# A change to a kernel

A Trainium2 kernel in Tile for eight cores. Each change is traced through the code before it is run; then its result is given, and at the end why.

## The inputs

From the reference program:

~~~python
D_MODEL = 1024
BATCH = 1
SEQ = 1024
DEPTH = 2
N_EVEN = (DEPTH + 1) // 2
N_ODD = DEPTH // 2
POOL_WIDTH = D_MODEL // 2
POOL_WINDOWS = (2, 4, 8, 16)
POOL_GROUPS = len(POOL_WINDOWS)
POOL_GROUP_DIM = POOL_WIDTH // POOL_GROUPS
DIFF_WIDTH = D_MODEL // 2
DIFF_HEAD_DIM = 64
DIFF_HEADS = DIFF_WIDTH // (2 * DIFF_HEAD_DIM)
EVEN_INNER = POOL_WIDTH + DIFF_WIDTH
EVEN_IN_COLS = POOL_WIDTH + 3 * DIFF_WIDTH + EVEN_INNER
EVEN_SPLITS = (POOL_WIDTH, POOL_WIDTH + DIFF_WIDTH, POOL_WIDTH + 2 * DIFF_WIDTH, POOL_WIDTH + 3 * DIFF_WIDTH)
ATTN_BLOCK = 128
RET_HEADS = 8
RET_KEY_DIM = D_MODEL // RET_HEADS
RET_VAL_DIM = D_MODEL // RET_HEADS
RET_QK = RET_HEADS * RET_KEY_DIM
RET_INNER = RET_HEADS * RET_VAL_DIM
RET_IN_COLS = 2 * RET_QK + 2 * RET_INNER
RET_SPLITS = (RET_QK, 2 * RET_QK, 2 * RET_QK + RET_INNER)
RET_CHUNK = 128
EPS = 1e-6
kernel_name = "hybrid_pool_diffattn_retention_gated"
_drawn_inputs = setup_float32
def setup_float32(seed: int = 0) -> dict:
    key = jax.random.key(0)
    ks = jax.random.split(key, 24)
    f32 = jnp.float32
    nrm = lambda k, shape, scale: jax.random.normal(k, shape, f32) * scale
    E, O = N_EVEN, N_ODD
    return {
        "x": jax.random.normal(ks[0], (BATCH, SEQ, D_MODEL), f32),
        "even_ln": 1.0 + nrm(ks[1], (E, D_MODEL), 0.05),
        "even_w_in": nrm(ks[2], (E, D_MODEL, EVEN_IN_COLS), D_MODEL ** -0.5),
        "even_pool_w": nrm(ks[3], (E, POOL_GROUPS, POOL_GROUP_DIM, POOL_GROUP_DIM), POOL_GROUP_DIM ** -0.5),
        "even_pool_scale": 1.0 + nrm(ks[4], (E, POOL_WIDTH), 0.1),
        "even_q_gain": 1.0 + nrm(ks[5], (E, DIFF_HEAD_DIM), 0.05),
        "even_k_gain": 1.0 + nrm(ks[6], (E, DIFF_HEAD_DIM), 0.05),
        "even_lam_q1": nrm(ks[7], (E, DIFF_HEAD_DIM), 0.1),
        "even_lam_k1": nrm(ks[8], (E, DIFF_HEAD_DIM), 0.1),
        "even_lam_q2": nrm(ks[9], (E, DIFF_HEAD_DIM), 0.1),
        "even_lam_k2": nrm(ks[10], (E, DIFF_HEAD_DIM), 0.1),
        "even_head_gain": 1.0 + nrm(ks[11], (E, 2 * DIFF_HEAD_DIM), 0.05),
        "even_w_out": nrm(ks[12], (E, EVEN_INNER, D_MODEL), EVEN_INNER ** -0.5),
        "odd_ln": 1.0 + nrm(ks[13], (O, D_MODEL), 0.05),
        "odd_w_in": nrm(ks[14], (O, D_MODEL, RET_IN_COLS), D_MODEL ** -0.5),
        "odd_norm_g": 1.0 + nrm(ks[15], (O, RET_INNER), 0.05),
        "odd_norm_b": nrm(ks[16], (O, RET_INNER), 0.02),
        "odd_w_out": nrm(ks[17], (O, RET_INNER, D_MODEL), RET_INNER ** -0.5),
    }
def setup_float32(seed=0):
    import zlib
    import numpy as np
    out = dict(_drawn_inputs(seed))
    spreads = {}
    factors = {'even_q_gain': 3.042,
     'even_k_gain': 2.947,
     'even_lam_k1': 33.104,
     'even_lam_q2': 8.0,
     'even_lam_k2': 31.451,
     'even_head_gain': 2.743,
     'odd_norm_b': 6.076,
     'even_lam_q1': 8.0,
     'odd_norm_g': 2.935}
    for name, (base, spread) in spreads.items():
        noise = np.random.default_rng([zlib.crc32(name.encode()), seed]).standard_normal(out[name].shape)
        drawn = base * np.exp(spread * noise) if base else spread * noise
        out[name] = __import__('jax').numpy.asarray(drawn.astype(out[name].dtype))
    for name, factor in factors.items():
        out[name] = (out[name] * factor).astype(out[name].dtype)
    return out
def setup_inputs():
    return {k: jnp.asarray(v).astype(jnp.bfloat16) for k, v in setup_float32(0).items()}
~~~

## The kernel

This version passes the check below. Parts that the changes do not touch are left out, as marked.

~~~python
import math
import numpy as np
import ml_dtypes
from concourse import mybir
import concourse.bass as bass
from concourse.replica_groups import get_dma_mask_from_physical, logical_to_physical_core_id
from concourse.libnrt import PhysicalAddress
AF = mybir.ActivationFunctionType
ALU = mybir.AluOpType
AX = mybir.AxisListType
BF = mybir.dt.bfloat16
F32 = mybir.dt.float32
HF = mybir.dt.float16
G8 = [list(range(8))]
EPS = 1e-6
NA = 69
WIN = 4
LAM_INIT = 0.8 - 0.6 * math.exp(-0.3 * 0)
def input_shard_spec():
    return {"x": (None, ("core_a", "core_b", "hbm"), None)}
def _consts():
    bf = ml_dtypes.bfloat16
    i = np.arange(128)
    ident = np.eye(128)
# ... lines 25 to 54 left out
def kernel(tc, ins, outs):
    nc = tc.nc
    V, A, P, T, S = nc.vector, nc.scalar, nc.gpsimd, nc.tensor, nc.sync
# ... lines 58 to 64 left out
    w_in = ins["even_w_in"][0]
    out = outs[0][0]
    def bc(ap, shape):
        return ap.broadcast_to(shape)
    def tt(eng, o, a, b, op=ALU.mult):
        return eng.tensor_tensor(o, a, b, op)
    import contextlib
    with contextlib.ExitStack() as es:
        cp = es.enter_context(tc.sbuf_pool(name="const", bufs=1))
        wp = es.enter_context(tc.sbuf_pool(name="work", bufs=2))
# ... lines 75 to 77 left out
        def psA(shape, dt=F32):
            return pp.tile(shape, dt, tag="A", bufs=3, name="psA")
        def psS(shape, dt=F32):
            return pp.tile(shape, dt, tag="S", bufs=2, name="psS")
        def psM(shape, dt=F32):
            return pp.tile(shape, dt, tag="M", bufs=1, name="psM")
        def psO(shape, dt=F32):
            return pp.tile(shape, dt, tag="O", bufs=2, name="psO")
        mp = contextlib.ExitStack()
        ET = mybir.EngineType
# ... lines 88 to 90 left out
        l0 = l0s.enter_context(tc.sbuf_pool(name="l0", bufs=1))
        A.preload_act_table_set("natural_log_exp_and_others")
        chain = []
        win = [WIN]
        def dep(a, b, kind=mybir.DependencyClass.Sync):
            tc.add_manual_dep(a.ins, b.ins.name, mybir.DependencyInfo(kind, mybir.DependencyReason.DATA), reason="order")
        def cd(out, in_, after=None):
            d = S.dma_start(out=out, in_=in_)
            if after is not None:
                dep(d, after)
            elif len(chain) >= win[0]:
                dep(d, chain[-win[0]])
            chain.append(d)
            return d
        xo = cp.tile([128, 1024], BF, name="xo")
        cst = cp.tile([128, 512], BF, name="cst")
        pft = cp.tile([128, 24], F32, name="pft")
        vecs = cp.tile([32, 128], BF, name="vecs")
        vec2 = cp.tile([32, 128], BF, name="vec2")
        ones_b = cp.tile([128, 128], BF, name="ones_b")
# ... lines 111 to 114 left out
        A.dma_start(out=cst[:, 0:128], in_=cst_d[:, 0:128])
        A.dma_start(out=vecs[0:8, :], in_=ins["even_ln"][0].rearrange("(k p) -> k p", p=128))
        def wt(name):
            return l0.tile([128, 8, 512], BF, tag="w", bufs=2, name=name)
        def ldw(t, src, c0, n, k0, kn, s0=None, after=None):
            s0 = c0 if s0 is None else s0
            cd(t[:, k0:k0 + kn, c0:c0 + n], src[k0 * 128:(k0 + kn) * 128, s0:s0 + n].rearrange("(k p) c -> p k c", p=128), after)
        pw = cp.tile([128, 4, 128], BF, name="pw")
        lamt = l0.tile([128, 4, 64], BF, name="lamt")
        qkT = l0.tile([NA, 8, 2, 128], HF, name="qkT")
        cor_t = l0.tile([128, 4, 16], F32, name="cor_t")
        small = [
# ... lines 127 to 133 left out
            (cst[:, 128:512], cst_d[:, 128:512]),
            (qkT[64:69, :, :, :].rearrange("p b q t -> p (b q t)"), aug_d[bass.ds(pid, 1)].rearrange("a p c -> (a p) c")),
            (pft[:], pf_d[bass.ds(pid, 1)].rearrange("a p c -> (a p) c")),
            (cor_t[:].rearrange("p g t -> p (g t)"), cor_d[bass.ds(pid, 1)].rearrange("a p c -> (a p) c")),
            (pw[:], ins["even_pool_w"][0].rearrange("g c d -> c g d")),
        ] + [(lamt[:, j, :], ins[n][0:1, :].broadcast_to([128, 64]))
             for j, n in enumerate(("even_lam_q1", "even_lam_k1", "even_lam_q2", "even_lam_k2"))]
        wk, wq, wu, wv = wt("wk"), wt("wq"), wt("wu"), wt("wv")
        for t, s0 in ((wk, 1024), (wq, 512), (wu, 0), (wv, 1536)):
            for k in range(0, 4 if t is wv else 8, 2):
                ldw(t, w_in, 0, 512, k, 2, s0)
                if (t is not wk or k >= 2) and len(small) > 5:
                    for o, i_ in small[:1]:
                        S.dma_start(out=o, in_=i_)
                    del small[:1]
        ident = cst[:, 0:128]
        maskq = cst[:, 128:256]
        maskk = cst[:, 256:384]
        m01 = cst[:, 384:512]
        identh = cp.tile([128, 128], HF, name="identh")
        epst = cp.tile([128, 1], F32, name="epst")
        V.memset(epst[:], EPS)
        nmx = l0.tile([128, 8, 66], HF, name="nmx")
        P.memset(nmx[:], 0.0)
        vsend = l0.tile([128, 8, 130], HF, name="vsend")
        P.memset(vsend[:, :, 128:130], 1.0)
        vaug = l0.tile([128, 8, 130], HF, name="vaug")
        qks = l0.tile([64, 8, 2, 128], HF, name="qks")
        wps = psS([128, 128])
        osend = l0.tile([128, 8, 128], BF, name="osend")
        orc = l0.tile([128, 8, 128], BF, name="orc")
        kvr = cp.tile([128, 8, 128], BF, name="kvr")
        stb = cp.tile([128, 8, 128], BF, name="stb")
        hth = l0.tile([128, 8, 16], HF, name="hth")
        hTh = l0.tile([128, 9, 128], HF, name="hTh")
        halo_t = l0.tile([128, 128], HF, name="halo_t")
        P.memset(hTh[:, 0, :], 0.0)
        cc = coll.enter_context(tc.collective(
            replica_groups=G8, sems=6,
            shared_outs=[qkT[0:64, :, :, :], vaug[:], hTh[:, 1:9, :], orc[:], kvr[:], stb[:]]))
        for _ in range(29):
            T.matmul(wps[:], ones_b[:], ones_b[:], start=True, stop=True)
        junk = cp.tile([128, 640], BF, name="junk")
        junk2 = cp.tile([128, 512], BF, name="junk2")
        sso = cp.tile([128, 2], F32, name="sso")
# ... lines 179 to 181 left out
        r_own = cp.tile([128, 1], F32, name="r_own")
        lno = cp.tile([128, 1], F32, name="lno")
        A.activation(lno[:], sso[:, 0:1], AF.Ln, scale=1.0 / 1024, bias=sso[:, 1:2])
        A.activation(r_own[:], lno[:], AF.Exp, scale=-0.5)
        diag = l0.tile([128, 128], HF, name="diag")
# ... lines 187 to 189 left out
        for _ in range(6):
            T.matmul(wps[:], ones_b[:], ones_b[:], start=True, stop=True)
        vcol = cp.tile([128, 32], F32, name="vcol")
        V.tensor_copy(vcol[:], vps[:])
        V.tensor_copy(identh[:], ident)
        hTx = l0.tile([128, 8, 144], HF, name="hTx")
# ... lines 196 to 198 left out
        for (k0, k1), hp in zip(hb, hps):
# ... lines 200 to 206 left out
        hg = cp.tile([128, 1], F32, name="hg")
        vcol2 = cp.tile([128, 32], F32, name="vcol2")
        gcol = cp.tile([64, 1], F32, name="gcol")
        def vec2T():
            vps2 = psM([128, 32], BF)
            T.transpose(vps2[:], vec2[:], ident[0:32, 0:32])
            V.tensor_copy(vcol2[:], vps2[:])
            V.tensor_scalar(gcol[:], vcol2[0:64, 29:30], vcol2[0:64, 30:31], 0.125, ALU.mult, ALU.mult)
            V.tensor_scalar(hg[:], vcol2[:, 12:13], 1.0 - LAM_INIT, None, ALU.mult)
        def proj0(w, ps=None, k0=0, k1=8):
            ps = psO([128, 512]) if ps is None else ps
            for k in range(k0, k1):
                T.matmul(ps[:], hTx[:, k, 16:144], w[:, k, :], start=k == 0, stop=k == 7)
            return ps
        kn = l0.tile([128, 8, 64], HF, name="kn")
        qn = l0.tile([128, 8, 64], HF, name="qn")
        sqi = []
        def sqred(ps, n):
            sq = wp.tile([128, 512], F32, name="sq" + n)
            s8 = wp.tile([128, 8], F32, name="s8" + n)
            for h in range(2):
                cs, q = slice(h * 256, h * 256 + 256), slice(h * 4, h * 4 + 4)
                sqi.append(A.activation(sq[:, cs], ps[:, cs], AF.Square))
                V.tensor_reduce(s8[:, q], sq[:, cs].rearrange("p (q e) -> p q e", q=4), AX.X, ALU.add)
            return s8
        def rscale(ps, s8, o):
            for h in range(2):
                cs, q = slice(h * 256, h * 256 + 256), slice(h * 4, h * 4 + 4)
                A.activation(s8[:, q], s8[:, q], AF.Ln, scale=1.0 / 64, bias=epst[:])
                A.activation(s8[:, q], s8[:, q], AF.Exp, scale=-0.5)
                tt(V, o[:, q, :], ps[:, cs].rearrange("p (q e) -> p q e", q=4), bc(s8[:, q].unsqueeze(2), [128, 4, 64]))
        def tr64(tq, src, j0, j1):
            for j in range(j0, j1):
                T.transpose(tq[:, j - j0, :], src[:, j, :], identh[:])
        def a2a(i, dst, src):
            return cc.remote_dma_broadcast_einops(dst, src, remote_sem=cc.sems[i], rearrange="R p S c -> S p R c")
        kp = proj0(wk)
# ... lines 244 to 247 left out
        i0 = cc.remote_dma_broadcast_einops(hTh[:, 1:9, :], hth[:].rearrange("p k t -> p (k t)"), remote_sem=cc.sems[0], repeat="R p c -> S p R c")
        cc.wait_inc(cc.sems[0], i0, acquire=[hTh[:, 1:9, :]])
        P.dma_start(out=halo_t[:], in_=hTh[:, bass.ds(pid, 1), :].rearrange("p a c -> p (a c)"))
        qp = proj0(wq)
        tk = psS([64, 8, 128], HF)
        tr64(tk, kn, 0, 8)
        q8 = sqred(qp, "q")
        A.copy(qks[:, 0:4, 1, :], tk[:, 0:4, :])
        vec2T()
        rscale(qp, q8, qn)
        A.copy(qks[:, 4:8, 1, :], tk[:, 4:8, :])
        up = [psA([128, 2, 144]) for _ in range(2)]
        def umm(k0, k1, h):
            c = slice(0, 16) if h else slice(16, 144)
            for k in range(k0, k1):
                for g in (2, 3, 0, 1):
                    T.matmul(up[g // 2][:, g % 2, c], wu[:, k, g * 128:(g + 1) * 128], hTx[:, k, c],
                             start=k == 0 and g % 2 == 0 and not h, stop=k == 7, skip_group_check=True)
        umm(0, 2, 0)
        for _ in range(14):
            T.matmul(wps[:], ones_b[:], ones_b[:], start=True, stop=True)
        tqa, tqb = psS([64, 4, 128], HF), psO([64, 4, 128], HF)
        tr64(tqa, qn, 0, 4)
        tr64(tqb, qn, 4, 8)
        V.tensor_scalar(qks[:, 0:4, 0, :], tqa[:], gcol[:], None, ALU.mult)
        A.activation(qks[:, 4:8, 0, :], tqb[:], AF.Copy, scale=gcol[:])
        i1 = a2a(1, qkT[0:64, :, :, :].rearrange("p r q t -> p r (q t)"), qks[:].rearrange("p r q t -> p r (q t)"))
        qk_sent = cc.last_trigger
        cc.wait_inc(cc.sems[1], i1, acquire=[qkT[0:64, :, :, :]])
        vp = psA([128, 4, 128])
        def vmm(k0, k1):
            for k in range(k0, k1):
                T.matmul(vp[:], hTx[:, k, 16:144], wv[:, k, :], start=k == 0, stop=k == 7)
        umm(2, 8, 0)
        vmm(0, 4)
        P.tensor_copy(hTx[:, :, 0:16], halo_t[:].rearrange("p (k t) -> p k t", k=8))
        umm(0, 8, 1)
        uT = l0.tile([128, 4, 144], F32, name="uT")
        A.copy(uT[:, 2:4, :], up[1][:])
        A.copy(uT[:, 0:2, :], up[0][:])
        mt = psM([128, 4, 128])
        def warm(n):
            for _ in range(n):
                T.matmul(mt[:, 3, :], ones_b[:], ones_b[:], start=True, stop=True)
        def vsend_():
            vs3 = vsend[:].rearrange("p (h m) e -> p h m e", m=2)
            A.copy(vs3[:, :, 0, 0:128], vp[:])
            V.tensor_copy(vs3[:, :, 1, 0:128], vs3[:, :, 0, 0:128])
            i2 = a2a(2, vaug[:], vsend[:])
            cc.wait_inc(cc.sems[2], i2, acquire=[vaug[:]])
        wz = l0.tile([128, 8, 1024], BF, name="wz")
        for k in range(4, 8, 2):
            ldw(wv, w_in, 0, 512, k, 2, 1536, after=qk_sent)
        for o, i_ in small:
            S.dma_start(out=o, in_=i_)
        wo0 = l0.tile([128, 8, 1024], BF, name="wo0")
        w1 = cp.tile([128, 8, 4096], BF, name="w1")
        wo1 = cp.tile([128, 4, 8, 256], BF, name="wo1")
        w_in1 = ins["odd_w_in"][0]
        win[0] = 3
        for k in range(8):
            ldw(wz, w_in, 0, 1024, k, 1, 2048)
        for k in range(8):
            ldw(wo0, ins["even_w_out"][0], 0, 1024, k, 1)
        win[0] = WIN
        for c0 in (2048, 1024):
            for k in range(8):
                ldw(w1, w_in1, c0, 1024, k, 1)
        for c0 in (3072, 3584):
            for k in range(0, 8, 2):
                ldw(w1, w_in1, c0, 512, k, 2)
        for k in range(8):
            ldw(w1, w_in1, 0, 1024, k, 1)
# ... lines 321 to 323 left out
        s2 = l0.tile([128, 4, 144], F32, name="s2")
        s4 = l0.tile([128, 3, 144], F32, name="s4")
        plT = l0.tile([128, 4, 128], HF, name="plT")
        mixT = l0.tile([128, 8, 128], BF, name="mixT")
        sz = l0.tile([128, 8, 128], BF, name="sz")
        tmpf = l0.tile([128, 8, 128], F32, name="tmpf")
        zp = [None, None]
        def zmm(h, k0, k1):
            if zp[h] is None:
                zp[h] = (psA, psS)[h]([128, 4, 128])
            for k in range(k0, k1):
                for a in range(4):
                    c0 = h * 512 + a * 128
                    T.matmul(zp[h][:, a, :], wz[:, k, c0:c0 + 128], hTx[:, k, 16:144],
                             start=k == 0 and a == 0, stop=k == 7, skip_group_check=True)
        add = ALU.add
        def pool_hi():
            tt(P, s2[:, 2:4, 1:144], uT[:, 2:4, 1:144], uT[:, 2:4, 0:143], add)
            tt(P, s4[:, 1:3, 3:144], s2[:, 2:4, 3:144], s2[:, 2:4, 1:142], add)
            tt(P, s2[:, 2:4, 7:144], s4[:, 1:3, 7:144], s4[:, 1:3, 3:140], add)
            tt(P, s4[:, 2, 15:144], s2[:, 3, 15:144], s2[:, 3, 7:136], add)
        def pool_lo():
            tt(P, s2[:, 0:2, 1:144], uT[:, 0:2, 1:144], uT[:, 0:2, 0:143], add)
            tt(P, s4[:, 0, 3:144], s2[:, 1, 3:144], s2[:, 1, 1:142], add)
        sums = (s2[:, 0, :], s4[:, 0, :], s2[:, 2, :], s4[:, 2, :])
        def pool_cor():
            for g in range(4):
                tt(P, sums[g][:, 16:32], sums[g][:, 16:32], cor_t[:, g, :])
        def pool_sub():
            for g in range(4):
                V.scalar_tensor_tensor(plT[:, g, :], sums[g][:, 16:144], 1.0 / (2 << g), uT[:, g, 16:144], ALU.mult, ALU.subtract)
        pz = []
        def pool2():
            ps = psS([128, 4, 128])
            for g in range(4):
                T.matmul(ps[:, g, :], pw[:, g, :], plT[:, g, :], start=True, stop=True)
            pz.append(ps)
        def pool3():
            for g in range(4):
                V.scalar_tensor_tensor(mixT[:, g, :], pz[0][:, g, :], vcol2[:, 8 + g:9 + g], sz[:, g, :], ALU.mult, ALU.mult)
        def chunks(ib):
            n = ib + 1
            return [(0, min(4, n))] + ([(4, n)] if n > 4 else [])
        nms = {}
        def pass1(ib, ci=None):
            cs = chunks(ib)
            if ci is None:
                for c in range(len(cs)):
                    pass1(ib, c)
                return
            k0, k1 = cs[ci]
            w = (k1 - k0) * 128
            sp = psS([128, 512])
            dg = k1 == ib + 1
            T.matmul(sp[:, 0:w], qkT[:, ib, 0, :], qkT[:, k0:k1, 1, :], start=True, stop=not dg)
            if dg:
                T.matmul(sp[:, w - 128:w], ident, maskq, start=False, stop=True)
            if len(cs) == 2:
                if ci == 0:
                    nms[ib] = wp.tile([128, 2], F32, name="nm")
                dst = nms[ib][:, ci:ci + 1]
            else:
                dst = nmx[:, ib, 64:65]
            V.tensor_reduce(dst, sp[:, 0:w], AX.X, ALU.max, negate=True)
            if ci == 1:
                tt(V, nmx[:, ib, 64:65], nms[ib][:, 0:1], nms[ib][:, 1:2], ALU.min)
        mr = [0]
        def mrow(ib):
            j = mr[0] % 3
            mr[0] += 1
            T.matmul(mt[0:65, j, :], nmx[:, ib, 0:65], identh[:], start=True, stop=True)
            A.copy(qkT[64:65, ib, 0, :], mt[64:65, j, :])
        pts = {}
        def pass2(ib):
            for ci, (k0, k1) in enumerate(chunks(ib)):
                w = (k1 - k0) * 128
                sp = psA([128, 512])
                for kb in range(k0, k1):
                    o = (kb - k0) * 128
                    T.matmul(sp[:, o:o + 128], qkT[:, kb, 1, :], qkT[:, ib, 0, :], start=True, stop=kb != ib)
                    if kb == ib:
                        T.matmul(sp[:, o:o + 128], ident, maskk, start=False, stop=True)
                pt = wp.tile([128, 512], BF, name="pt", bufs=8)
                A.activation(pt[:, 0:w], sp[:, 0:w], AF.Exp)
                pts[ib, ci] = pt
        ops = {}
        def pv(ib):
            pr = ib // 2
            if pr not in ops:
                ops[pr] = psO([128, 2, 129])
            for ci, (k0, k1) in enumerate(chunks(ib)):
                for kb in range(k0, k1):
                    o = (kb - k0) * 128
                    T.matmul(ops[pr][:, ib % 2, :], pts[ib, ci][:, o:o + 128], vaug[:, kb, 0:129], start=kb == 0, stop=kb == ib)
        recs = {}
        def rec(pr):
            recs[pr] = wp.tile([128, 2], F32, name="rec")
            V.reciprocal(recs[pr][:], ops[pr][:, :, 128])
        def mul(pr):
            tt(V, osend[:, 2 * pr:2 * pr + 2, :], ops[pr][:, :, 0:128], bc(recs[pr][:].unsqueeze(2), [128, 2, 128]))
        zh = [slice(0, 4), slice(4, 8)]
        def zexp(h):
            A.activation(tmpf[:, zh[h], :], zp[h][:], AF.Exp, scale=-1.0)
        def zmin(h):
            V.tensor_scalar(tmpf[:, zh[h], :], tmpf[:, zh[h], :], 1e18, 1.0, ALU.min, ALU.add)
        def zsig(h):
            A.activation(tmpf[:, zh[h], :], tmpf[:, zh[h], :], AF.Ln)
            A.activation(tmpf[:, zh[h], :], tmpf[:, zh[h], :], AF.Exp, scale=-1.0)
        pass1(3)
        pass1(2)
        pool_hi()
        pool_lo()
        pool_cor()
        warm(4)
        pass1(7, 0)
        mrow(3)
        warm(4)
        pass1(7, 1)
        mrow(2)
        pass2(3)
        pass1(6, 0)
        pass2(2)
        vmm(4, 6)
        pass1(6, 1)
        mrow(7)
        vmm(6, 8)
        vsend_()
        pass1(5, 0)
        pass2(7)
        pass1(5, 1)
        mrow(6)
        pass1(4, 0)
        pass2(6)
        pass1(4, 1)
        mrow(5)
        pv(3)
        pv(2)
        pass1(1)
        rec(1)
        pass2(5)
        pv(7)
        pass1(0)
        mul(1)
        mrow(4)
        pv(6)
        lp = l0.tile([128, 2, 64], F32, name="lp")
        l2 = cp.tile([128, 2], F32, name="l2")
        nlam = cp.tile([128, 1], F32, name="nlam")
        lv = lamt[:].rearrange("p (a b) e -> p a b e", b=2)
        tt(V, lp[:], lv[:, :, 0, :], lv[:, :, 1, :])
        V.tensor_reduce(l2[:], lp[:], AX.X, ALU.add)
        A.activation(l2[:], l2[:], AF.Exp)
        V.scalar_tensor_tensor(nlam[:], l2[:, 1:2], -LAM_INIT, l2[:, 0:1], ALU.add, ALU.subtract)
        rec(3)
        pass2(4)
        mrow(1)
        mrow(0)
        mul(3)
        zmm(0, 0, 3)
        pv(5)
        pass2(1)
        pass2(0)
        zmm(0, 3, 5)
        pv(4)
        rec(2)
        zmm(0, 5, 8)
        zexp(0)
        mul(2)
        pv(1)
        pv(0)
        rec(0)
        mul(0)
        i3 = a2a(3, orc[:], osend[:])
        cc.wait_inc(cc.sems[3], i3, acquire=[orc[:]])
        zmin(0)
        zmm(1, 0, 8)
        zsig(0)
        pool_sub()
        tt(V, sz[:, 0:4, :], tmpf[:, 0:4, :], zp[0][:])
        zexp(1)
        zmin(1)
        pool2()
        zsig(1)
        pool3()
        x1p = [psA([128, 4, 128]) for _ in range(2)]
        def x1mm(h, k0, k1):
            for k in range(k0, k1):
                for a in range(4):
                    T.matmul(x1p[h][:, a, :], wo0[:, k, h * 512 + a * 128:h * 512 + (a + 1) * 128], mixT[:, k, :],
                             start=False, stop=k == 7, skip_group_check=True)
        for h in range(2):
            for a in range(4):
                T.matmul(x1p[h][:, a, :], xo[:, h * 512 + a * 128:h * 512 + (a + 1) * 128], ident, start=a == 0, stop=False, skip_group_check=True)
        x1mm(0, 0, 4)
        x1mm(1, 0, 4)
        warm(8)
        od = l0.tile([128, 4, 128], BF, name="od")
        ov = orc[:].rearrange("p (h m) e -> p h m e", m=2)
        osq = l0.tile([128, 4, 128], BF, name="osq")
        oss = cp.tile([128, 4], F32, name="oss")
        on = l0.tile([128, 4, 128], BF, name="on")
        tpo = [psO([128, 2, 128], BF) for _ in range(2)]
        for h in range(2):
            hs = slice(2 * h, 2 * h + 2)
            V.scalar_tensor_tensor(od[:, hs, :], ov[:, hs, 1, :], nlam[:], ov[:, hs, 0, :], ALU.mult, ALU.add)
            A.activation(osq[:, 2 * h, :], od[:, 2 * h, :], AF.Square, accum_out=oss[:, 2 * h:2 * h + 1])
            V.scalar_tensor_tensor(osq[:, 2 * h + 1, :], od[:, 2 * h + 1, :], 1.0, od[:, 2 * h + 1, :], ALU.mult, ALU.mult,
                                   accum_out=oss[:, 2 * h + 1:2 * h + 2])
            A.activation(oss[:, hs], oss[:, hs], AF.Ln, scale=1.0 / 128, bias=epst[:])
            A.activation(oss[:, hs], oss[:, hs], AF.Exp, scale=-0.5)
        tt(V, sz[:, 4:8, :], tmpf[:, 4:8, :], zp[1][:])
        for k in range(4):
            V.tensor_scalar(on[:, k, :], od[:, k, :], oss[:, k:k + 1], None, ALU.mult)
            T.transpose(tpo[k // 2][:, k % 2, :], on[:, k, :], ident)
        for h in range(2):
            V.scalar_tensor_tensor(mixT[:, 4 + 2 * h:6 + 2 * h, :], tpo[h][:], hg[:], sz[:, 4 + 2 * h:6 + 2 * h, :], ALU.mult, ALU.mult)
        x1b = cp.tile([128, 8, 128], BF, name="x1b")
        h1T = cp.tile([128, 8, 128], BF, name="h1T")
        sq1 = cp.tile([128, 8, 128], BF, name="sq1")
        x1mm(0, 4, 6)
        x1mm(1, 4, 6)
        x1mm(0, 6, 8)
        x1mm(1, 6, 8)
        hsl = [slice(0, 4), slice(4, 8)]
        tt(V, h1T[:, 0:4, :], x1p[0][:], bc(vcol2[:, 0:4].unsqueeze(2), [128, 4, 128]))
        for k in range(4, 8):
            A.activation(h1T[:, k, :], x1p[1][:, k - 4, :], AF.Copy, scale=vcol2[:, k:k + 1])
        V.tensor_copy(x1b[:, 0:4, :], x1p[0][:])
        A.activation(sq1[:, 4:8, :], x1p[1][:], AF.Square)
        A.activation(sq1[:, 0:4, :], x1p[0][:], AF.Square)
        A.copy(x1b[:, 4:8, :], x1p[1][:])
        rall = cp.tile([128, 129], F32, name="rall")
        r1 = rall[:, 128:129]
        r1sq = cp.tile([128, 1], F32, name="r1sq")
        gqk = cp.tile([128, 16], F32, name="gqk")
        def stats1():
            rps = psM([128, 129])
            for k in range(8):
                T.matmul(rps[:, 0:128], ones_b[:], sq1[:, k, :], start=k == 0, stop=k == 7)
            for k in range(8):
                T.matmul(rps[:, 128:129], sq1[:, k, :], ones_b[:, 0:1], start=k == 0, stop=k == 7)
            A.activation(rall[:], rps[:], AF.Ln, scale=1.0 / 1024, bias=epst[:])
            A.activation(r1sq[:], r1, AF.Exp, scale=-1.0)
            A.activation(rall[:], rall[:], AF.Exp, scale=-0.5)
            V.tensor_scalar(gqk[:, 8:16], pft[:, 8:16], r1sq[:], None, ALU.mult)
            V.tensor_scalar(gqk[:, 0:8], pft[:, 0:8], r1, None, ALU.mult)
        l0s.close()
        l1 = es.enter_context(tc.sbuf_pool(name="l1", bufs=1, reuse_waits="tile"))
        kvf = l1.tile([128, 3, 128], F32, name="kvf")
        kvp = l1.tile([128, 8, 128], BF, name="kvp")
        kvs = l1.tile([128, 8, 128], BF, name="kvs")
        vc = l1.tile([128, 8, 128], BF, name="vc")
        kh = l1.tile([128, 8, 128], BF, name="kh")
        qh = l1.tile([128, 8, 128], BF, name="qh")
        mean = l1.tile([128, 8], F32, name="mean")
        khT = l1.tile([128, 8, 128], BF, name="khT")
        qhT = l1.tile([128, 8, 128], BF, name="qhT")
        PT = l1.tile([128, 8, 128], BF, name="PT")
        zs = l1.tile([128, 8, 128], BF, name="zs1")
        tz = l1.tile([128, 8, 128], BF, name="tz")
        te = l1.tile([128, 8, 128], F32, name="te")
        rl = l1.tile([128, 8, 128], F32, name="rl")
        osq1 = l1.tile([128, 8, 128], BF, name="osq1")
        rs = l1.tile([128, 8, 128], BF, name="rs")
        oa = l1.tile([128, 8, 128], BF, name="oa")
        ga = l1.tile([128, 8, 128], BF, name="ga")
        gb = l1.tile([128, 8, 128], BF, name="gb")
        sz1 = l1.tile([128, 8, 128], BF, name="sz1")
        mx1 = l1.tile([128, 8, 128], BF, name="mx1")
        def proj(c0):
            ps = psA([128, 512])
            for k in range(8):
                T.matmul(ps[:], h1T[:, k, :], w1[:, k, c0:c0 + 512], start=k == 0, stop=k == 7)
            return ps
        def vproj(h):
            vp = proj(2048 + h * 512)
            vv = vp[:].rearrange("p (a e) -> p a e", a=4)
            V.tensor_reduce(mean[:, hsl[h]], vv, AX.X, ALU.add)
            V.tensor_scalar(mean[:, hsl[h]], mean[:, hsl[h]], 1.0 / 128, None, ALU.mult)
            tt(V, vc[:, hsl[h], :], vv, bc(mean[:, hsl[h]].unsqueeze(2), [128, 4, 128]), ALU.subtract)
        def kproj(h):
            kp = proj(1024 + h * 512)
            tt(V, kh[:, hsl[h], :], kp[:].rearrange("p (a e) -> p a e", a=4), bc(gqk[:, 8 + h * 4:12 + h * 4].unsqueeze(2), [128, 4, 128]))
        def qproj(h, ps=None, k0=0, k1=8):
            ps = psA([128, 512]) if ps is None else ps
            for k in range(k0, k1):
                T.matmul(ps[:], h1T[:, k, :], w1[:, k, h * 512:h * 512 + 512], start=k == 0, stop=k == 7)
            if k1 == 8:
                tt(V, qh[:, hsl[h], :], ps[:].rearrange("p (a e) -> p a e", a=4), bc(gqk[:, h * 4:h * 4 + 4].unsqueeze(2), [128, 4, 128]))
            return ps
        def kv(h):
            st = psS([128, 4, 128])
            for a in range(4):
                T.matmul(st[:, a, :], kh[:, h * 4 + a, :], vc[:, h * 4 + a, :], start=True, stop=True)
            A.copy(kvs[:, hsl[h], :], st[:])
        def tr(h, src, dst):
            tk = psS([128, 4, 128], BF)
            for a in range(4):
                T.transpose(tk[:, a, :], src[:, h * 4 + a, :], ident)
            A.copy(dst[:, hsl[h], :], tk[:])
        def inner(h):
            sp = psS([128, 4, 128])
            for a in range(4):
                T.matmul(sp[:, a, :], khT[:, h * 4 + a, :], qhT[:, h * 4 + a, :], start=True, stop=True)
            tt(V, PT[:, hsl[h], :], sp[:], bc(m01.unsqueeze(1), [128, 4, 128]))
        def zproj(h, zq=None, k0=0, k1=8):
            zq = psA([128, 4, 128]) if zq is None else zq
            for k in range(k0, k1):
# ... lines 632 to 639 left out
        def zsg(h):
            A.activation(te[:, hsl[h], :], te[:, hsl[h], :], AF.Ln)
            A.activation(tz[:, hsl[h], :], te[:, hsl[h], :], AF.Exp, scale=-1.0)
        ot = {}
        def cross(h):
            op = psO([128, 4, 128])
            for a in range(4):
                hd = h * 4 + a
                T.matmul(op[:, a, :], vc[:, hd, :], PT[:, hd, :], start=True, stop=False)
                T.matmul(op[:, a, :], stb[:, hd, :], qhT[:, hd, :], start=False, stop=True)
            ot[h] = op
        def gates(h):
            hs = hsl[h]
            tt(V, sz1[:, hs, :], tz[:, hs, :], zs[:, hs, :])
            for a in range(4 * h, 4 * h + 4):
                V.tensor_scalar(ga[:, a, :], sz1[:, a, :], vcol2[:, 13 + a:14 + a], None, ALU.mult)
                V.tensor_scalar(gb[:, a, :], sz1[:, a, :], vcol2[:, 21 + a:22 + a], None, ALU.mult)
        def nsq(j):
            h, hs = j // 2, slice(2 * j, 2 * j + 2)
            A.activation(osq1[:, hs, :], ot[h][:, 2 * (j % 2):2 * (j % 2) + 2, :], AF.Square)
        def nrs(j):
            hs = slice(2 * j, 2 * j + 2)
            vp = psS([128, 2, 128])
            T.matmul(vp[:], ones_b[:], osq1[:, hs, :], start=True, stop=True)
            A.activation(rl[:, hs, :], vp[:], AF.Ln, scale=1.0 / 128, bias=epst[:])
            A.activation(rs[:, hs, :], rl[:, hs, :], AF.Exp, scale=-0.5)
        def oga(h):
            tt(V, oa[:, hsl[h], :], ot[h][:], ga[:, hsl[h], :])
        def mix(j):
            hs = slice(2 * j, 2 * j + 2)
            tt(V, mx1[:, hs, :], oa[:, hs, :], rs[:, hs, :])
            tt(V, mx1[:, hs, :], mx1[:, hs, :], gb[:, hs, :], ALU.add)
# ... lines 672 to 680 left out
        i4 = a2a(4, kvr[:], kvs[:])
        cc.wait_inc(cc.sems[4], i4, acquire=[kvr[:]])
        tr(1, kh, khT)
        zproj(0, z0, 4, 8)
# ... lines 685 to 695 left out
        i5 = a2a(5, stb[:], kvp[:])
        cc.wait_inc(cc.sems[5], i5, acquire=[stb[:]])
        zsg(1)
        gates(0)
# ... lines 700 to 706 left out
        fin = l1.tile([128, 4, 256], BF, name="fin")
        allo = l1.tile([128, 4, 8, 256], BF, name="allo")
        fps = [psA([128, 256]) for _ in range(3)]
        def resid(j):
            for a in range(2):
                T.matmul(fps[j][:, a * 128:(a + 1) * 128], x1b[:, 2 * j + a, :], ident, start=a == 0, stop=False, skip_group_check=True)
        def fmm(j, k0, k1):
            for k in range(k0, k1):
                T.matmul(fps[j][:], mx1[:, k, :], wo1[:, j, k, :], start=False, stop=k == 7, skip_group_check=True)
# ... lines 716 to 746 left out
        with tc.collective(replica_groups=G8, shared_outs=[allo[:]], sems=4) as cc:
            for arm in tc.SwitchCoreId([mybir.EngineType.Pool, mybir.EngineType.SP]):
# ... lines 749 to 751 left out
                def mask(r):
                    src = logical_to_physical_core_id(arm.logical - me + r, arm.node_id_4)
                    return get_dma_mask_from_physical(src, dst)
# ... lines 755 to 757 left out
                else:
                    cc.wait_entry_barrier(synchronizes=[allo[:]])
                    for j in range(4):
                        S.dma_start(out[0:128, j * 256:(j + 1) * 256], fin[:, j, :])
                    tot = sum(mask(r).bit_count() for r in range(1, 8))
                    for j in range(4):
                        cc.wait_inc(cc.sems[j], tot, acquire=[allo[:, j, :, :]])
                        S.dma_start(out[128:1024, j * 256:(j + 1) * 256].rearrange("(r p) c -> p r c", p=128), allo[:, j, 1:8, :])
~~~

## The check

Each version is built for the chip and then run in the instruction-level simulator with its race detector on. The run must end, and the outputs must be finite and agree with the reference within bounds. A version can fail by a data race, a semaphore race, a deadlock, NaN or inf, wrong values, a read of memory that it has not written, or a refusal by the build. The simulator fills memory that was never written with NaN and refuses most reads of bytes that still belong to an earlier tile. Tile gives a tile its slot at its first write; tiles of one tag take their slots in the order in which the code first writes them, while other ready work may be reordered; a deadlock over slots is found when the kernel is built.

## Change 1, to the kernel above

~~~diff
--- before.py
+++ after.py
@@ -138,9 +138,9 @@
             (pw[:], ins["even_pool_w"][0].rearrange("g c d -> c g d")),
         ] + [(lamt[:, j, :], ins[n][0:1, :].broadcast_to([128, 64]))
              for j, n in enumerate(("even_lam_q1", "even_lam_k1", "even_lam_q2", "even_lam_k2"))]
-        wk, wq, wu, wv = wt("wk"), wt("wq"), wt("wu"), wt("wv")
-        for t, s0 in ((wk, 1024), (wq, 512), (wu, 0), (wv, 1536)):
-            for k in range(0, 4 if t is wv else 8, 2):
+        wk, wq, wv, wu = wt("wk"), wt("wq"), wt("wv"), wt("wu")
+        for t, s0 in ((wk, 1024), (wq, 512), (wv, 1536)):
+            for k in range(0, 8, 2):
                 ldw(t, w_in, 0, 512, k, 2, s0)
                 if (t is not wk or k >= 2) and len(small) > 5:
                     for o, i_ in small[:1]:
@@ -256,14 +256,12 @@
         vec2T()
         rscale(qp, q8, qn)
         A.copy(qks[:, 4:8, 1, :], tk[:, 4:8, :])
-        up = [psA([128, 2, 144]) for _ in range(2)]
-        def umm(k0, k1, h):
-            c = slice(0, 16) if h else slice(16, 144)
+        vp = psA([128, 4, 128])
+        def vmm(k0, k1):
             for k in range(k0, k1):
-                for g in (2, 3, 0, 1):
-                    T.matmul(up[g // 2][:, g % 2, c], wu[:, k, g * 128:(g + 1) * 128], hTx[:, k, c],
-                             start=k == 0 and g % 2 == 0 and not h, stop=k == 7, skip_group_check=True)
-        umm(0, 2, 0)
+                vm = T.matmul(vp[:], hTx[:, k, 16:144], wv[:, k, :], start=k == 0, stop=k == 7)
+            return vm
+        vmm(0, 2)
         for _ in range(14):
             T.matmul(wps[:], ones_b[:], ones_b[:], start=True, stop=True)
         tqa, tqb = psS([64, 4, 128], HF), psO([64, 4, 128], HF)
@@ -272,41 +270,48 @@
         V.tensor_scalar(qks[:, 0:4, 0, :], tqa[:], gcol[:], None, ALU.mult)
         A.activation(qks[:, 4:8, 0, :], tqb[:], AF.Copy, scale=gcol[:])
         i1 = a2a(1, qkT[0:64, :, :, :].rearrange("p r q t -> p r (q t)"), qks[:].rearrange("p r q t -> p r (q t)"))
-        qk_sent = cc.last_trigger
         cc.wait_inc(cc.sems[1], i1, acquire=[qkT[0:64, :, :, :]])
-        vp = psA([128, 4, 128])
-        def vmm(k0, k1):
+        v_last = vmm(2, 8)
+        P.tensor_copy(hTx[:, :, 0:16], halo_t[:].rearrange("p (k t) -> p k t", k=8))
+        up = []
+        def umm(k0, k1, h):
+            if not up:
+                up.extend([psA([128, 2, 144]), psA([128, 2, 144])])
+            c = slice(0, 16) if h else slice(16, 144)
             for k in range(k0, k1):
-                T.matmul(vp[:], hTx[:, k, 16:144], wv[:, k, :], start=k == 0, stop=k == 7)
-        umm(2, 8, 0)
-        vmm(0, 4)
-        P.tensor_copy(hTx[:, :, 0:16], halo_t[:].rearrange("p (k t) -> p k t", k=8))
-        umm(0, 8, 1)
+                for g in (2, 3, 0, 1):
+                    T.matmul(up[g // 2][:, g % 2, c], wu[:, k, g * 128:(g + 1) * 128], hTx[:, k, c],
+                             start=k == 0 and g % 2 == 0 and not h, stop=k == 7, skip_group_check=True)
         uT = l0.tile([128, 4, 144], F32, name="uT")
-        A.copy(uT[:, 2:4, :], up[1][:])
-        A.copy(uT[:, 0:2, :], up[0][:])
+        def u_evac(i):
+            A.copy(uT[:, 2 * i:2 * i + 2, :], up[i][:])
         mt = psM([128, 4, 128])
         def warm(n):
             for _ in range(n):
                 T.matmul(mt[:, 3, :], ones_b[:], ones_b[:], start=True, stop=True)
-        def vsend_():
-            vs3 = vsend[:].rearrange("p (h m) e -> p h m e", m=2)
+        vs3 = vsend[:].rearrange("p (h m) e -> p h m e", m=2)
+        def v_evac():
             A.copy(vs3[:, :, 0, 0:128], vp[:])
+        def v_copy():
             V.tensor_copy(vs3[:, :, 1, 0:128], vs3[:, :, 0, 0:128])
+        def v_send():
             i2 = a2a(2, vaug[:], vsend[:])
             cc.wait_inc(cc.sems[2], i2, acquire=[vaug[:]])
+        def o_send():
+            i3 = a2a(3, orc[:], osend[:])
+            cc.wait_inc(cc.sems[3], i3, acquire=[orc[:]])
         wz = l0.tile([128, 8, 1024], BF, name="wz")
-        for k in range(4, 8, 2):
-            ldw(wv, w_in, 0, 512, k, 2, 1536, after=qk_sent)
-        for o, i_ in small:
+        for k in range(0, 8, 2):
+            ldw(wu, w_in, 0, 512, k, 2, 0, after=v_last if k == 0 else None)
+        for o, i_ in small[1:]:
             S.dma_start(out=o, in_=i_)
         wo0 = l0.tile([128, 8, 1024], BF, name="wo0")
         w1 = cp.tile([128, 8, 4096], BF, name="w1")
         wo1 = cp.tile([128, 4, 8, 256], BF, name="wo1")
         w_in1 = ins["odd_w_in"][0]
-        win[0] = 3
         for k in range(8):
             ldw(wz, w_in, 0, 1024, k, 1, 2048)
+        S.dma_start(out=small[0][0], in_=small[0][1])
         for k in range(8):
             ldw(wo0, ins["even_w_out"][0], 0, 1024, k, 1)
         win[0] = WIN
@@ -349,63 +354,62 @@
         def pool_cor():
             for g in range(4):
                 tt(P, sums[g][:, 16:32], sums[g][:, 16:32], cor_t[:, g, :])
-        def pool_sub():
-            for g in range(4):
-                V.scalar_tensor_tensor(plT[:, g, :], sums[g][:, 16:144], 1.0 / (2 << g), uT[:, g, 16:144], ALU.mult, ALU.subtract)
+        def pool_sub(g):
+            V.scalar_tensor_tensor(plT[:, g, :], sums[g][:, 16:144], 1.0 / (2 << g), uT[:, g, 16:144], ALU.mult, ALU.subtract)
         pz = []
         def pool2():
             ps = psS([128, 4, 128])
             for g in range(4):
                 T.matmul(ps[:, g, :], pw[:, g, :], plT[:, g, :], start=True, stop=True)
             pz.append(ps)
-        def pool3():
-            for g in range(4):
-                V.scalar_tensor_tensor(mixT[:, g, :], pz[0][:, g, :], vcol2[:, 8 + g:9 + g], sz[:, g, :], ALU.mult, ALU.mult)
+        def pool3(g):
+            V.scalar_tensor_tensor(mixT[:, g, :], pz[0][:, g, :], vcol2[:, 8 + g:9 + g], sz[:, g, :], ALU.mult, ALU.mult)
         def chunks(ib):
             n = ib + 1
             return [(0, min(4, n))] + ([(4, n)] if n > 4 else [])
         nms = {}
-        def pass1(ib, ci=None):
-            cs = chunks(ib)
-            if ci is None:
-                for c in range(len(cs)):
-                    pass1(ib, c)
-                return
-            k0, k1 = cs[ci]
+        sps = {}
+        def p1mm(ib, ci):
+            k0, k1 = chunks(ib)[ci]
             w = (k1 - k0) * 128
-            sp = psS([128, 512])
+            sps[ib, ci] = sp = psS([128, 512])
             dg = k1 == ib + 1
             T.matmul(sp[:, 0:w], qkT[:, ib, 0, :], qkT[:, k0:k1, 1, :], start=True, stop=not dg)
             if dg:
                 T.matmul(sp[:, w - 128:w], ident, maskq, start=False, stop=True)
+        def p1red(ib, ci):
+            cs = chunks(ib)
+            k0, k1 = cs[ci]
             if len(cs) == 2:
-                if ci == 0:
-                    nms[ib] = wp.tile([128, 2], F32, name="nm")
+                if ib not in nms:
+                    nms[ib] = wp.tile([128, 2], F32, name="nm", bufs=4)
                 dst = nms[ib][:, ci:ci + 1]
             else:
                 dst = nmx[:, ib, 64:65]
-            V.tensor_reduce(dst, sp[:, 0:w], AX.X, ALU.max, negate=True)
-            if ci == 1:
-                tt(V, nmx[:, ib, 64:65], nms[ib][:, 0:1], nms[ib][:, 1:2], ALU.min)
-        mr = [0]
-        def mrow(ib):
-            j = mr[0] % 3
-            mr[0] += 1
-            T.matmul(mt[0:65, j, :], nmx[:, ib, 0:65], identh[:], start=True, stop=True)
-            A.copy(qkT[64:65, ib, 0, :], mt[64:65, j, :])
+            V.tensor_reduce(dst, sps[ib, ci][:, 0:(k1 - k0) * 128], AX.X, ALU.max, negate=True)
+        def p1cmb(ib):
+            tt(V, nmx[:, ib, 64:65], nms[ib][:, 0:1], nms[ib][:, 1:2], ALU.min)
+        mrs = {}
+        def mrmm(ib):
+            mrs[ib] = len(mrs) % 3
+            T.matmul(mt[0:65, mrs[ib], :], nmx[:, ib, 0:65], identh[:], start=True, stop=True)
+        def mrcp(ib):
+            A.copy(qkT[64:65, ib, 0, :], mt[64:65, mrs[ib], :])
         pts = {}
-        def pass2(ib):
-            for ci, (k0, k1) in enumerate(chunks(ib)):
-                w = (k1 - k0) * 128
-                sp = psA([128, 512])
-                for kb in range(k0, k1):
-                    o = (kb - k0) * 128
-                    T.matmul(sp[:, o:o + 128], qkT[:, kb, 1, :], qkT[:, ib, 0, :], start=True, stop=kb != ib)
-                    if kb == ib:
-                        T.matmul(sp[:, o:o + 128], ident, maskk, start=False, stop=True)
-                pt = wp.tile([128, 512], BF, name="pt", bufs=8)
-                A.activation(pt[:, 0:w], sp[:, 0:w], AF.Exp)
-                pts[ib, ci] = pt
+        def p2mm(ib, ci):
+            k0, k1 = chunks(ib)[ci]
+            sps[ib, ci] = sp = psA([128, 512])
+            for kb in range(k0, k1):
+                o = (kb - k0) * 128
+                T.matmul(sp[:, o:o + 128], qkT[:, kb, 1, :], qkT[:, ib, 0, :], start=True, stop=kb != ib)
+                if kb == ib:
+                    T.matmul(sp[:, o:o + 128], ident, maskk, start=False, stop=True)
+        def p2exp(ib, ci):
+            k0, k1 = chunks(ib)[ci]
+            w = (k1 - k0) * 128
+            pt = wp.tile([128, 512], BF, name="pt", bufs=12)
+            A.activation(pt[:, 0:w], sps[ib, ci][:, 0:w], AF.Exp)
+            pts[ib, ci] = pt
         ops = {}
         def pv(ib):
             pr = ib // 2
@@ -426,124 +430,244 @@
             A.activation(tmpf[:, zh[h], :], zp[h][:], AF.Exp, scale=-1.0)
         def zmin(h):
             V.tensor_scalar(tmpf[:, zh[h], :], tmpf[:, zh[h], :], 1e18, 1.0, ALU.min, ALU.add)
-        def zsig(h):
+        def zln(h):
             A.activation(tmpf[:, zh[h], :], tmpf[:, zh[h], :], AF.Ln)
+        def zex2(h):
             A.activation(tmpf[:, zh[h], :], tmpf[:, zh[h], :], AF.Exp, scale=-1.0)
-        pass1(3)
-        pass1(2)
-        pool_hi()
-        pool_lo()
-        pool_cor()
-        warm(4)
-        pass1(7, 0)
-        mrow(3)
-        warm(4)
-        pass1(7, 1)
-        mrow(2)
-        pass2(3)
-        pass1(6, 0)
-        pass2(2)
-        vmm(4, 6)
-        pass1(6, 1)
-        mrow(7)
-        vmm(6, 8)
-        vsend_()
-        pass1(5, 0)
-        pass2(7)
-        pass1(5, 1)
-        mrow(6)
-        pass1(4, 0)
-        pass2(6)
-        pass1(4, 1)
-        mrow(5)
-        pv(3)
-        pv(2)
-        pass1(1)
-        rec(1)
-        pass2(5)
-        pv(7)
-        pass1(0)
-        mul(1)
-        mrow(4)
-        pv(6)
+        def szm(h):
+            tt(V, sz[:, zh[h], :], tmpf[:, zh[h], :], zp[h][:])
         lp = l0.tile([128, 2, 64], F32, name="lp")
         l2 = cp.tile([128, 2], F32, name="l2")
         nlam = cp.tile([128, 1], F32, name="nlam")
         lv = lamt[:].rearrange("p (a b) e -> p a b e", b=2)
-        tt(V, lp[:], lv[:, :, 0, :], lv[:, :, 1, :])
-        V.tensor_reduce(l2[:], lp[:], AX.X, ALU.add)
-        A.activation(l2[:], l2[:], AF.Exp)
-        V.scalar_tensor_tensor(nlam[:], l2[:, 1:2], -LAM_INIT, l2[:, 0:1], ALU.add, ALU.subtract)
-        rec(3)
-        pass2(4)
-        mrow(1)
-        mrow(0)
-        mul(3)
-        zmm(0, 0, 3)
-        pv(5)
-        pass2(1)
-        pass2(0)
-        zmm(0, 3, 5)
-        pv(4)
-        rec(2)
-        zmm(0, 5, 8)
-        zexp(0)
-        mul(2)
-        pv(1)
-        pv(0)
-        rec(0)
-        mul(0)
-        i3 = a2a(3, orc[:], osend[:])
-        cc.wait_inc(cc.sems[3], i3, acquire=[orc[:]])
-        zmin(0)
-        zmm(1, 0, 8)
-        zsig(0)
-        pool_sub()
-        tt(V, sz[:, 0:4, :], tmpf[:, 0:4, :], zp[0][:])
-        zexp(1)
-        zmin(1)
-        pool2()
-        zsig(1)
-        pool3()
-        x1p = [psA([128, 4, 128]) for _ in range(2)]
+        def lam1():
+            tt(V, lp[:], lv[:, :, 0, :], lv[:, :, 1, :])
+        def lam2():
+            V.tensor_reduce(l2[:], lp[:], AX.X, ALU.add)
+        def lamx():
+            A.activation(l2[:], l2[:], AF.Exp)
+        def lam3():
+            V.scalar_tensor_tensor(nlam[:], l2[:, 1:2], -LAM_INIT, l2[:, 0:1], ALU.add, ALU.subtract)
+        x1p = [None, None]
+        x1n = [0, 0]
         def x1mm(h, k0, k1):
             for k in range(k0, k1):
+                x1n[h] += 1
                 for a in range(4):
                     T.matmul(x1p[h][:, a, :], wo0[:, k, h * 512 + a * 128:h * 512 + (a + 1) * 128], mixT[:, k, :],
-                             start=False, stop=k == 7, skip_group_check=True)
-        for h in range(2):
+                             start=False, stop=x1n[h] == 8, skip_group_check=True)
+        def x1res(h):
+            x1p[h] = psA([128, 4, 128])
             for a in range(4):
                 T.matmul(x1p[h][:, a, :], xo[:, h * 512 + a * 128:h * 512 + (a + 1) * 128], ident, start=a == 0, stop=False, skip_group_check=True)
-        x1mm(0, 0, 4)
-        x1mm(1, 0, 4)
-        warm(8)
         od = l0.tile([128, 4, 128], BF, name="od")
         ov = orc[:].rearrange("p (h m) e -> p h m e", m=2)
         osq = l0.tile([128, 4, 128], BF, name="osq")
         oss = cp.tile([128, 4], F32, name="oss")
         on = l0.tile([128, 4, 128], BF, name="on")
-        tpo = [psO([128, 2, 128], BF) for _ in range(2)]
-        for h in range(2):
-            hs = slice(2 * h, 2 * h + 2)
-            V.scalar_tensor_tensor(od[:, hs, :], ov[:, hs, 1, :], nlam[:], ov[:, hs, 0, :], ALU.mult, ALU.add)
+        tpo = [None, None]
+        oh = [slice(0, 2), slice(2, 4)]
+        def odm(h):
+            V.scalar_tensor_tensor(od[:, oh[h], :], ov[:, oh[h], 1, :], nlam[:], ov[:, oh[h], 0, :], ALU.mult, ALU.add)
+        def osqa(h):
             A.activation(osq[:, 2 * h, :], od[:, 2 * h, :], AF.Square, accum_out=oss[:, 2 * h:2 * h + 1])
+        def osqd(h):
             V.scalar_tensor_tensor(osq[:, 2 * h + 1, :], od[:, 2 * h + 1, :], 1.0, od[:, 2 * h + 1, :], ALU.mult, ALU.mult,
                                    accum_out=oss[:, 2 * h + 1:2 * h + 2])
-            A.activation(oss[:, hs], oss[:, hs], AF.Ln, scale=1.0 / 128, bias=epst[:])
-            A.activation(oss[:, hs], oss[:, hs], AF.Exp, scale=-0.5)
-        tt(V, sz[:, 4:8, :], tmpf[:, 4:8, :], zp[1][:])
-        for k in range(4):
+        def oln(h):
+            A.activation(oss[:, oh[h]], oss[:, oh[h]], AF.Ln, scale=1.0 / 128, bias=epst[:])
+        def oex(h):
+            A.activation(oss[:, oh[h]], oss[:, oh[h]], AF.Exp, scale=-0.5)
+        def onm(k):
             V.tensor_scalar(on[:, k, :], od[:, k, :], oss[:, k:k + 1], None, ALU.mult)
+        def ont(k):
+            if tpo[k // 2] is None:
+                tpo[k // 2] = psO([128, 2, 128], BF)
             T.transpose(tpo[k // 2][:, k % 2, :], on[:, k, :], ident)
-        for h in range(2):
+        def mixhi(h):
             V.scalar_tensor_tensor(mixT[:, 4 + 2 * h:6 + 2 * h, :], tpo[h][:], hg[:], sz[:, 4 + 2 * h:6 + 2 * h, :], ALU.mult, ALU.mult)
+        v_evac()
+        v_copy()
+        v_send()
+        p1mm(7, 0)
+        p1mm(7, 1)
+        p1red(7, 0)
+        umm(0, 1, 0)
+        p1red(7, 1)
+        p1mm(3, 0)
+        umm(1, 2, 0)
+        p1red(3, 0)
+        p1mm(5, 1)
+        umm(2, 3, 0)
+        umm(3, 4, 0)
+        p1cmb(7)
+        p1red(5, 1)
+        mrmm(7)
+        p1mm(5, 0)
+        mrcp(7)
+        p1mm(6, 1)
+        p1red(5, 0)
+        p2mm(7, 1)
+        umm(4, 5, 0)
+        p1red(6, 1)
+        p2exp(7, 1)
+        umm(5, 6, 0)
+        p1mm(6, 0)
+        p1cmb(5)
+        umm(6, 7, 0)
+        p1red(6, 0)
+        p1mm(4, 0)
+        mrmm(3)
+        umm(7, 8, 0)
+        mrcp(3)
+        umm(0, 8, 1)
+        p1red(4, 0)
+        p1cmb(6)
+        mrmm(6)
+        p1mm(4, 1)
+        lam1()
+        u_evac(0)
+        p1mm(2, 0)
+        p1red(4, 1)
+        mrcp(6)
+        p2mm(7, 0)
+        u_evac(1)
+        lam2()
+        p1red(2, 0)
+        mrmm(5)
+        p1mm(0, 0)
+        lamx()
+        p2exp(7, 0)
+        p2mm(6, 1)
+        pool_hi()
+        p1red(0, 0)
+        p2mm(6, 0)
+        lam3()
+        mrcp(5)
+        p1cmb(4)
+        p1mm(1, 0)
+        p2exp(6, 1)
+        pv(7)
+        p1red(1, 0)
+        p2exp(6, 0)
+        mrmm(2)
+        p2mm(5, 1)
+        mrcp(2)
+        p2mm(3, 0)
+        p2exp(5, 1)
+        p2mm(2, 0)
+        p2exp(3, 0)
+        mrmm(4)
+        p2mm(5, 0)
+        pv(6)
+        mrcp(4)
+        p2exp(2, 0)
+        p2mm(4, 1)
+        mrmm(1)
+        pool_lo()
+        rec(3)
+        pv(3)
+        p2exp(5, 0)
+        mul(3)
+        p2mm(4, 0)
+        mrcp(1)
+        pv(2)
+        p2exp(4, 1)
+        pv(5)
+        p2exp(4, 0)
+        rec(1)
+        mul(1)
+        mrmm(0)
+        p2mm(1, 0)
+        pool_cor()
+        pv(4)
+        mrcp(0)
+        p2exp(1, 0)
+        p2mm(0, 0)
+        zmm(0, 0, 1)
+        rec(2)
+        p2exp(0, 0)
+        pv(1)
+        mul(2)
+        x1res(1)
+        pv(0)
+        pool_sub(1)
+        zmm(0, 1, 2)
+        pool_sub(2)
+        rec(0)
+        zmm(0, 2, 3)
+        pool_sub(0)
+        zmm(0, 3, 4)
+        mul(0)
+        zmm(0, 4, 5)
+        pool_sub(3)
+        zmm(0, 5, 6)
+        o_send()
+        zmm(0, 6, 7)
+        zmm(0, 7, 8)
+        pool2()
+        zexp(0)
+        zmm(1, 0, 1)
+        zmm(1, 1, 2)
+        zmm(1, 2, 3)
+        zmin(0)
+        zmm(1, 3, 4)
+        zln(0)
+        zmm(1, 4, 5)
+        zmm(1, 5, 6)
+        zmm(1, 6, 7)
+        zex2(0)
+        odm(1)
+        x1res(0)
+        odm(0)
+        zmm(1, 7, 8)
+        osqa(1)
+        osqd(1)
+        zexp(1)
+        szm(0)
+        osqa(0)
+        zmin(1)
+        oln(1)
+        pool3(1)
+        oex(1)
+        zln(1)
+        pool3(3)
+        x1mm(1, 1, 2)
+        onm(3)
+        onm(2)
+        x1mm(0, 1, 2)
+        zex2(1)
+        ont(3)
+        osqd(0)
+        ont(2)
+        pool3(2)
+        x1mm(1, 3, 4)
+        x1mm(0, 3, 4)
+        pool3(0)
+        oln(0)
+        szm(1)
+        x1mm(0, 2, 3)
+        oex(0)
+        x1mm(0, 0, 1)
+        x1mm(1, 0, 1)
+        onm(0)
+        mixhi(1)
+        x1mm(1, 2, 3)
+        ont(0)
+        onm(1)
+        x1mm(1, 6, 7)
+        ont(1)
+        x1mm(1, 7, 8)
+        mixhi(0)
+        x1mm(0, 7, 8)
+        x1mm(0, 6, 7)
+        x1mm(1, 5, 6)
+        x1mm(1, 4, 5)
+        x1mm(0, 4, 5)
+        x1mm(0, 5, 6)
         x1b = cp.tile([128, 8, 128], BF, name="x1b")
         h1T = cp.tile([128, 8, 128], BF, name="h1T")
         sq1 = cp.tile([128, 8, 128], BF, name="sq1")
-        x1mm(0, 4, 6)
-        x1mm(1, 4, 6)
-        x1mm(0, 6, 8)
-        x1mm(1, 6, 8)
         hsl = [slice(0, 4), slice(4, 8)]
         tt(V, h1T[:, 0:4, :], x1p[0][:], bc(vcol2[:, 0:4].unsqueeze(2), [128, 4, 128]))
         for k in range(4, 8):
~~~

### Trace

1. Hunks in diff order.
 - Weights, tag "w", bufs=2: the order becomes wk, wq, wv, wu. All of wv loads early.
 - `vmm(0, 2)` replaces `umm(0, 2, 0)`. vp becomes the first of these "A" tiles.
 - `vmm(2, 8)` returns `v_last`. `up` is allocated inside umm, and the send helpers are split. wu loads with `after=v_last`, `pw` loads after wz, and `win[0] = 3` goes.
 - pass1, pass2 and mrow are split into p1mm/p1red/p1cmb, mrmm/mrcp and p2mm/p2exp. nm gets bufs=4 and pt bufs=12.
 - The z, lambda, od and x1 code becomes helpers, called in one flat list. Every `warm` call shown there goes.

2. Weight slots. wk and wq take the two "w" slots. wv's first DMA needs wk's release (after `kp = proj0(wk)`), and wu needs wq's (after `qp = proj0(wq)`). Can `after=v_last` close a cycle? v_last reads wv and `hTx[:, k, 16:144]`, and none of its shown inputs is written by a later S DMA. `dep` names `.ins` of a matmul result and of a DMA, in the direction already used. For k=2 the chain has 12 or more entries, so `chain[-4]` exists. No cycle.

3. The `small` list. Pops stop at five entries. The loop now offers 3 + 4 + 4 = 11 pops instead of 13. The printed tail has nine entries, and lines 127 to 133 are left out. If they hold one entry a line, 16 - 11 = 5 remain, with pw at index 0. Any surplus would be the tail of cst, qkT, pft and cor_t, issued by `small[1:]` or as `small[0]`. Are the readers later? lamt is read in lam1 and pw in pool2, both after those DMAs in the code.

4. vp and up. vp's group spans `vmm(0, 2)` and `vmm(2, 8)` with one start, alone in its bank. For up, k=0 issues g=2 with start (bank of up[1] cleared), then g=3 without start onto clear bits; g=0 and g=1 do the same in up[0]. The Trainium skill's PSUM page says a matmul without the first flag overwrites where the bit is clear and adds where it is set. `umm(0, 8, 1)` therefore overwrites columns 0:16 at k=0 and adds from k=1. Those columns of hTx come from `P.tensor_copy(hTx[:, :, 0:16], ...)`, earlier in the code. `u_evac` follows every umm.

5. "S" slots (2). (7,0) and (7,1) follow tk, wps and tqa, whose last uses are earlier. (3,0) follows `p1red(7, 0)` and `p1red(7, 1)`. (5,1) follows `p1red(3, 0)`; (5,0) follows `p1red(5, 1)`; (6,1) is live beside (5,0); (6,0) follows `p1red(6, 1)`. (4,0) follows `p1red(6, 0)`. (2,0) is live beside (4,1) only. Then come (0,0), (1,0), pool2's tile and zp[1]. Never three live, and each release precedes the next first write in code order.

6. "A" slots (3). vp, up[1], up[0]; p2mm(7,1) takes vp's slot after `v_evac()`. p2mm(7,0) follows `p2exp(7, 1)` and `u_evac(0)`; p2mm(6,1) and (6,0) follow `u_evac(1)` and `p2exp(7, 0)`. From (5,1) to (0,0) at most two await their exp. zp[0], x1p[1] and x1p[0] then fill the three, after `p2exp(0, 0)`. "O" (2): ops[3], ops[1]; ops[2] opens in `pv(5)` after `mul(3)`, ops[0] in `pv(1)` after `mul(1)`, tpo[1] after `mul(2)`, tpo[0] after `mul(0)`. No slot cycle remains.

7. The max row. mrs slots: 7→0, 3→1, 6→2, 5→0, 2→1, 4→2, 1→0, 0→1. Does a slot get overwritten before its copy? mrcp(7) precedes mrmm(5), mrcp(3) precedes mrmm(2), mrcp(6) precedes mrmm(4), mrcp(5) precedes mrmm(1), mrcp(2) precedes mrmm(0). Each mrmm follows its final p1red or p1cmb: `p1cmb(6)` has both (6,1) and (6,0) before it, and `p1cmb(4)` both of its own. Since mrcp(ib) changes qkT row 64, every p1mm(ib) must come first, which it does.

8. The shared dictionary `sps[ib, ci]`. Can p1red read the pass-2 tile? p2mm(ib, ·) follows mrcp(ib), which follows both reductions. For (4,1): mrcp(4), `p2exp(2, 0)`, `p2mm(4, 1)`. All twelve p2exp calls appear. pv(7) follows both of its exps; pv(5) follows `p2exp(5, 0)`; pv(0) follows `p2exp(0, 0)`. Twelve pt tiles meet bufs=12, and four nm tiles meet bufs=4.

9. Sends. `v_send` comes after v_evac and v_copy, and the ones column was memset earlier. `o_send` follows mul(3), mul(1), mul(2) and mul(0). Semaphores 2 and 3 each still have one send and one wait. No core's send of i1 depends on i2, so moving i2 earlier adds no cross-core wait loop.

10. Pool, gate and output order. `pool_hi` follows u_evac(1); pool_cor precedes all four pool_sub, which precede pool2. zmm covers k=0..7 for both halves before each zexp. szm(0) precedes every pool3; szm(1) precedes `mixhi(1)`. x1mm for h=1 takes k = 1,3,0,2,6,7,5,4 and for h=0 k = 1,3,2,0,7,6,4,5: eight each, stop at the eighth, after x1res. Each mixT block is written first: `pool3(0)` before `x1mm(0, 0, 1)`, mixhi(1) before k=6 and 7, mixhi(0) before k=4 and 5. oln(0) follows `osqd(0)`, and ont(1) follows onm(1).

11. SBUF space, bytes per partition, printed tiles. const: w1 65536, wo1 16384 and the rest about 18944, in all about 100864. l0: w, wz and wo0 49152 plus 44832, in all 93984. work: pt 12288, nm 128, rec 64, plus sq and s8. With one tag for each of sq and s8 (the default tag is the variable name) sq is 4096 and s8 64, total about 211488, against about 212,800 (224 - 16, about 208 KiB). If the tag followed `name="sq" + n` with two slots each reserved, the total would be about 215648, over the limit by about 2,800. The tag rule as stated keeps it about 1,300 under. Tiles in the left-out lines cannot be counted, so this stays the open risk.

12. Weighing. Data flow, slots, accumulation flags and sends all close. The riskiest new access is the reuse of `mt` by mrmm against mrcp, closed by `A.copy(qkT[64:65, ib, 0, :], mt[64:65, mrs[ib], :])` preceding each third mrmm in the list. The one remaining doubt is four more KiB for pt near the limit, which would be refused by the build. The forecast is a pass, with that refusal as the next likeliest outcome.

Verdict before the run: it passes the check (chance of passing: 69 in 100).

### Result

The version was refused by the build.

~~~text
ValueError: Not enough space for pool "l0" with 91.78125 kb per partition, max_allocated=0 in MemoryType.SB. There was 89.03125 kb per partition left
Pool allocated at kernel.py:106
~~~

## Trying a fix

Pool "l0" asks for 91.78125 KiB, 93984 bytes, exactly step 11's count. The message leaves it 89.03125 KiB, 91168 bytes, so 2816 are missing. The change leaves the printed tiles of l0 alone and grows "work", opened earlier: `bufs=12` for pt adds four slots of 1024 bytes, and `bufs=4` for nm adds two padded slots of 32 bytes. Without those 4160 bytes l0 had 1344 to spare. Step 11 relied on one shared tag for each of sq and s8; its other branch, over by about 2,800, agrees with the message. At least 2816 bytes must come back. The pt count set the fault off and alone can pay; nm's growth is too small. Eight pt slots return 4096 and suffice for the new order of exps and pv calls.

~~~diff
--- before.py
+++ after.py
@@ -408,5 +408,5 @@
             k0, k1 = chunks(ib)[ci]
             w = (k1 - k0) * 128
-            pt = wp.tile([128, 512], BF, name="pt", bufs=12)
+            pt = wp.tile([128, 512], BF, name="pt", bufs=8)
             A.activation(pt[:, 0:w], sps[ib, ci][:, 0:w], AF.Exp)
             pts[ib, ci] = pt
~~~

Space left for l0 rises to 93.03125 KiB against 91.78125, 1.25 KiB spare. The new risk is slot reuse: the ninth pt, in `p2exp(4, 1)`, needs a tile freed by `pv(7)`; the tenth likewise; the eleventh and twelfth need those freed by `pv(6)`. Both calls stand earlier in the list, so no slot cycle arises. The build stopped before any run, so a race or the left-out part of `small` may still hide a second fault. Chance of passing: 86 in 100.

The patched version passed the check.

The pass confirms that `bufs=8` frees enough space, and that the rest of the change raises no fault that the check reports; the patched version was not run on a chip. The patch cures the fault and gives up four of twelve pt slots. "alone can pay" holds only between the two raised counts: one shared tag for `sq` would also return 4096 bytes, and `bufs=9` would leave 256 spare by the arithmetic.

## Why change 1 failed

The deciding rule is in the message: a pool must fit in the bytes left by the pools that stay open beside it. The Trainium skill's SBUF page gives about 208 KiB usable per partition on trn2. Before the change, the smaller slot counts of the `work` pool protected the `l0` allocation.

On a chip. The build refuses this version, so no program exists and nothing reaches a chip.

The trace in hindsight. Step 11 went wrong, in choosing between its two totals. It took "one tag for each of sq and s8 (the default tag is the variable name)" and found about 1,300 bytes spare. The code says `name="sq" + n` and `name="s8" + n`, and a second name, whose call would be among the lines left out, costs a second pair of slots for each.

The one-tag reading would have left about 95,300 bytes before any left-out tile, enough for l0, so the message points to tags that follow the given name. The explicit string, built anew for each call, was the printed sign. Step 12 then called the space a doubt and forecast a pass, although one reading already failed and the other was thin.

Step 6 also puts the first write of `zp[0]` after `p2exp(0, 0)`, although `zmm(0, 0, 1)` stands before it in the list; only that pass-2 tile is live beside it there, so its finding of no slot cycle stands, and the patched version built and passed.

To carry over. When a change raises `bufs` on a tile in a kernel whose SBUF is almost full, add up in bytes all the pools that stay open beside each other. Count each distinct `name` string as its own set of slots unless a `tag` is given, as this refusal indicates.
